# A change to a kernel

A Trainium2 kernel in raw Bass. Each change is traced through the code before it is run; then its result is given, and at the end why.

## The inputs

From the reference program:

~~~python
D_MODEL = 1024
BATCH = 1
SEQ = 512
DEPTH = 1
GRID_W = 64
WIN_H_MAX = 8
WIN_W = 16
ATTN_HEADS = 8
ATTN_HEAD_DIM = 64
ATTN_WIDTH = ATTN_HEADS * ATTN_HEAD_DIM
DN_HEADS = 4
DN_HEAD_DIM = 128
DN_WIDTH = DN_HEADS * DN_HEAD_DIM
DN_CONV = 5
DN_CHUNK = 64
D_MIX = ATTN_WIDTH + DN_WIDTH
IN_COLS = 3 * ATTN_WIDTH + 4 * DN_WIDTH + 4 * DN_HEADS
N_GROUPS = 8
EXPERTS_PER_GROUP = 8
N_EXPERTS = N_GROUPS * EXPERTS_PER_GROUP
TOP_K_IN_GROUP = 2
D_EXPERT = D_MODEL // 4
MOE_BLOCK = 256
EPS = 1e-6
ML_HEADS = 4
ML_HEAD_DIM = 256
ML_W = ML_HEADS * ML_HEAD_DIM
ML_CHUNK = 64
SC_W = D_MODEL
CONV_K = 3
SB_HEADS = 16
SB_HEAD_DIM = 64
SB_W = SB_HEADS * SB_HEAD_DIM
SB_BLOCK = 128
N_BRANCH = 3
D_FF = 4 * D_MODEL
SPLIT_SIZES = (ML_W, ML_W, ML_W, ML_W, ML_HEADS, ML_HEADS,
               SC_W, SC_W, SC_W,
               SB_W, SB_W, SB_W,
               D_MODEL, D_MODEL, D_MODEL)
N_IN = sum(SPLIT_SIZES)
_drawn_inputs = setup_inputs
def setup_inputs(seed=0):
    out = dict(first_inputs(seed))
    for name, value in second_inputs(seed + 1).items():
        if name != "x":
            out[name + "_2"] = value
    return out
def setup_inputs(seed=0):
    import zlib
    import numpy as np
    out = dict(_drawn_inputs(seed))
    spreads = {}
    factors = {'ln1_g': 2.751,
     'attn_q_norm_g': 3.846,
     'attn_k_norm_g': 4.367,
     'attn_out_norm_g': 11.996,
     'dn_out_norm_g': 5.118,
     'ln2_g': 3.954,
     'router_group_b': 6.877,
     'router_expert_b': 4.398,
     'ml_norm_g_2': 149.328,
     'norm_mlp_g_2': 10.296,
     'norm_final_g_2': 23.435,
     'conv_w_2': 2.881,
     'w_sc_proj_2': 2.892,
     'w_sb_proj_2': 4.328}
    for name, (base, spread) in spreads.items():
        noise = np.random.default_rng([zlib.crc32(name.encode()), seed]).standard_normal(out[name].shape)
        drawn = base * np.exp(spread * noise) if base else spread * noise
        out[name] = __import__('jax').numpy.asarray(drawn.astype(out[name].dtype))
    for name, factor in factors.items():
        out[name] = (out[name] * factor).astype(out[name].dtype)
    return out
~~~

## The kernel

This version passes the check below. Parts that the changes do not touch are left out, as marked.

~~~python
from contextlib import ExitStack
import numpy as np
import concourse.bass as bass
from concourse import mybir
F32 = mybir.dt.float32
F32R = mybir.dt.float32r
I32 = mybir.dt.int32
U32 = mybir.dt.uint32
ALU = mybir.AluOpType
ACT = mybir.ActivationFunctionType
X_AXIS = mybir.AxisListType.X
P = 128
T = 512
TT = T // P
D = 1024
KT = D // P
EPS = 1e-6
HA, DA = 8, 64
# ... lines 19 to 21 left out
HD, DD = 4, 128
CONV = 5
NG, EG = 8, 8
NE = NG * EG
DE = 256
SLOTS = 2 * T
BLK = 64
HM, DM = 4, 256
HS, DS = 16, 64
DFF = 4 * D
UNIT = 2048
UC = UNIT // KT
RAW = 4
SPLIT = 2
BIG = 1e30
# ... lines 37 to 55 left out
def build(nc, x_in, cols_in, rows_in, consts_in, bias_in, w_in, w_ab, w_out, w_router, w_gate, w_up, w_down,
          w_in2, w_gates2, w_ml, w_sc, w_sb, w_out2, w_up2, w_down2, gfin_in, out, upto=None, blk=BLK):
# ... lines 58 to 60 left out
    for i in range(3 * BANK):
        h = nc.alloc_semaphore(f"local{i}")
        holders[h.num] = h
    first_sem = min(holders)
    banks = [list(range(first_sem + b * BANK, first_sem + (b + 1) * BANK)) for b in range(3)]
    used = {}
    def local(name):
        k = len(stages)
        i = used.get(k, 0)
        used[k] = i + 1
        num = banks[k % 3][i]
        if num in holders:
            nc.release_semaphore(holders[num])
        holders[num] = nc.alloc_semaphore(name, num=num)
        return holders[num]
    def sem(name):
        return nc.alloc_semaphore(name)
# ... lines 78 to 83 left out
    o_b = o_a + 2 * KT * T * 4
    o_m = o_b + 2 * KT * T * 4
    o_p = o_m + KT * T * 4
    o_w = o_p + 4608
    end = 229344
    KB = 1024
    def at(name, offset, shape, dt=F32):
        size = int(np.prod(shape[1:])) * 4
        assert offset % 32 == 0 and offset + size <= end, (name, offset, size, end)
        return nc.alloc_sbuf_tensor_at(name, shape, dt, offset=offset)
# ... lines 94 to 103 left out
    act_hi = at("act_hi", o_a, [P, KT, T], F32R)
    act_lo = at("act_lo", o_a + 16 * KB, [P, KT, T], F32R)
    PS = nc.alloc_psum_tensor("PS", [P, 8, 512], F32)
    const = {n: consts[:, i, :] for i, n in enumerate(CONSTS)}
    ident, ones = const["ident"], const["ones"]
    def col(name, j=0):
        return cols[:, COLS[name] + j:COLS[name] + j + 1]
    def row(name, n):
        return rows[:, ROWS[name]:ROWS[name] + n]
    def middle(ap, n):
        return ap.rearrange("p (a f) -> p a f", a=1).broadcast_to([P, n, ap.shape[-1]])
    raw_full = [sem(f"raw_full{i}") for i in range(RAW)]
    hi_ready, lo_ready = sem("hi_ready"), sem("lo_ready")
    pe_unit = sem("pe_unit")
    evac = sem("evac")
    done = {n: sem(f"{n}_stage") for n in ("pe", "act", "dve", "pool")}
    steps = {n: sem(f"{n}_steps") for n in ("act", "dve", "pool")}
    passed = {n: sem(f"{n}_passed") for n in ("sp", "pe", "pool")}
    def pass_wait(eng, name):
        eng.sem_inc(passed[name], 1)
    s_load = sem("s_load")
    s_small = sem("s_small")
    small_uses = []
    s_out = sem("s_out")
    class Steps:
        def __init__(self, eng, name):
            self.eng, self.sem, self.n = eng, steps[name], 0
        def __call__(self, ins):
            ins.then_inc(self.sem, 1)
            self.n += 1
            return self.n
        def wait(self, n=None):
            self.eng.wait_ge(self.sem, self.n if n is None else n)
        def then(self, ins):
            self(ins)
            self.wait()
    class Stream:
        n = 0
        dense = 0
    def raw_slot(u):
        return u % RAW
    def load_unit(sp, u, u_reg, view, src):
        if isinstance(u_reg, int):
            if u_reg >= RAW:
                sp.wait_ge(lo_ready, u_reg - RAW + 1)
        else:
            sp.wait_ge(lo_ready, u_reg - (RAW - 1))
            pass_wait(sp, "sp")
        dst = raw[:, raw_slot(u), :]
        if view:
            dst = dst.rearrange(view[0], **view[1])
        sp.dma_start(dst, src).then_inc(raw_full[raw_slot(u)], 16)
# ... lines 156 to 163 left out
    def split_hi(act, u, u_reg, uses, wide=False):
# ... lines 165 to 172 left out
        act.wait_ge(raw_full[raw_slot(u)], uses * 16)
        nc.scalar.activation(parts(u, wide)[0], raw[:, raw_slot(u), :], ACT.Copy).then_inc(hi_ready, 1)
    def split_lo(dve, u, u_reg, wide=False):
        if isinstance(u_reg, int) and u_reg >= TOTAL["n"]:
            return
        dve.wait_ge(hi_ready, u_reg + 1)
        hi, lo = parts(u, wide)
        nc.vector.tensor_tensor(lo, raw[:, raw_slot(u), :], hi.bitcast(F32),
# ... lines 181 to 189 stand in the diff
            return 2 * (j % 2)
        def psum_of(j):
            b = PS[:, bank(j):bank(j) + 2, :]
            if modes[j] == "token":
                return b.rearrange("p b (t c) -> p (b t) c", c=UC)
            return b
        def sp_part(sp):
            for j, src in enumerate(sources):
                if j < loaded:
                    continue
                load_unit(sp, u0 + j, u0 + j, ("p (c n) -> p c n", dict(c=KT)), src.rearrange("(c p) n -> p c n", p=P))
        def pe_part(pe):
            for j in range(n):
                u = u0 + j
                pe.wait_ge(lo_ready, u + 1)
                if j >= 2:
                    pe.wait_ge(evac, e0 + j - 1)
# ... lines 207 to 220 stand in the diff
        def taker(eng, st, j):
            eng.wait_ge(pe_unit, u0 + j + 1)
            out_fn(eng, st, j, psum_of(j)).then_inc(evac, 1)
# ... lines 224 to 239 stand in the diff
        s_t = local(f"{tag}_t")
        def pe_part(pe):
            for c in range(n_c):
                for tt in range(TT):
                    last = nc.tensor.transpose(PS[:, c % 8, tt * P:(tt + 1) * P], src_tile(tt, c), ident)
                last.then_inc(s_t, 1)
        s_h = local(f"{tag}_h")
        def act_part(act, st):
            for c in range(n_c):
                act.wait_ge(s_t, c + 1)
                dst = dst_f32[:, c, :] if dst_f32 is not None else dst_hi[:, c, :]
                g = gain(c) if gain else 1.0
                nc.scalar.activation(dst, PS[:, c % 8, :], ACT.Copy, scale=g).then_inc(s_h, 1)
        def dve_part(dve, st):
            if dst_f32 is not None:
                return
            for c in range(n_c):
                dve.wait_ge(s_h, c + 1)
                g = gain(c) if gain else 1.0
                nc.vector.scalar_tensor_tensor(dst_lo[:, c, :], PS[:, c % 8, :], g, dst_hi[:, c, :].bitcast(F32),
                                               ALU.mult, ALU.subtract)
        add_stage(pe=pe_part, act=act_part, dve=dve_part)
    def normalise(tag, src, dst, ss, inv, width, scratch, eps_scale=None, extra=1.0):
# ... lines 263 to 269 left out
        def act_part(act, st):
            for i in range(chunks):
                if few:
                    if i < 2:
                        nc.scalar.activation(sc[:, i, :], src[:, i, :], ACT.Square, accum_out=ss[:, i:i + 1]).then_inc(s_sq, 1)
                else:
                    nc.scalar.activation(sc[:, i * gc:(i + 1) * gc, :], src[:, i * gc:(i + 1) * gc, :], ACT.Square).then_inc(s_sq, 1)
            act.wait_ge(s_var, 1)
            nc.scalar.activation(inv, ss, ACT.Sqrt).then_inc(s_std, 1)
        def dve_part(dve, st):
# ... lines 280 to 288 left out
            st.wait()
# ... lines 290 to 299 left out
        add_stage(act=act_part, dve=dve_part)
    xv = x_in.rearrange("o (t p) d -> p (o t) d", p=P)
    o_w2 = o_w
    attn_bias = at("attn_bias", o_w + 8 * KB, [P, HA, KROWS, GW])
# ... lines 304 to 306 left out
    stat_b = at("stat_b", o_w + 128, [P, 32])
    def first_sp(sp):
        for tt in range(TT):
            sp.dma_start(x[:, tt, :], xv[:, tt, :]).then_inc(s_load, 16)
        sp.dma_start(consts[:, :, :], consts_in).then_inc(s_load, 16)
        sp.dma_start(cols[:, :], cols_in).then_inc(s_load, 16)
# ... lines 313 to 320 stand in the diff
            split_hi(act, u, u, 1)
    def first_dve(dve, st):
        dve.wait_ge(s_load, 7 * 16)
        for u in range(SPLIT):
            split_lo(dve, u, u)
    add_stage(sp=first_sp, act=first_act, dve=first_dve, pe=lambda pe: pe.wait_ge(s_load, 7 * 16), pool=first_pool)
    normalise("n1", x[:, :, :], xn[:, :, :], stat_a[:, 0:TT], stat_b[:, 0:TT], D, sq_b[:, :])
    transposes("t1", lambda tt, c: xn[:, tt, c * P:(c + 1) * P], lambda c: col("ln1", c))
# ... lines 329 to 346 left out
    def attention():
# ... lines 348 to 358 left out
        def pe_part(pe):
# ... lines 360 to 390 left out
        def act_part(act, st):
            def copy(u):
# ... lines 393 to 395 left out
                nc.scalar.activation(probT[:, u % 2, :, :].rearrange("p a b -> p (a b)"), PS[:, 2 + u % 2, :], ACT.Copy).then_inc(s_pts, 1)
# ... lines 397 to 405 left out
        def dve_part(dve, st):
# ... lines 407 to 415 left out
            for u in range(N):
# ... lines 417 to 421 left out
                st.then(nc.vector.tensor_tensor_reduce(
                    out=logit[:, u % 2, :], in0=PS[:, u % 2, :],
                    in1=attn_bias[:, h, k0:k0 + GH, :].rearrange("p r c -> p (r c)"),
                    scale=1.0, scalar=-3e38, op0=ALU.add, op1=ALU.max, accum_out=mx[:, u:u + 1]))
# ... lines 426 to 429 left out
        add_stage(pe=pe_part, act=act_part, dve=dve_part)
# ... lines 431 to 434 left out
    normalise("nao", o_tok[:, :, :], attn_n[:, :, :], stat_q[:, 0, 0:TT], stat_q[:, 1, 0:TT], 512, sq_o[:, :])
    transposes("tao", lambda tt, c: attn_n[:, tt, c * P:(c + 1) * P], lambda c: col("attn_out", c), n_c=4, dst_f32=mix)
    conv_in = at("conv_in", o_b, [P, 12, T + CONV - 1])
    z_tok = at("z_tok", o_w, [P, TT, 512])
    ab_w = at("ab_w", o_b + 25 * KB, [P, KT, 16])
    ab_wh = at("ab_wh", o_b + 25 * KB + 512, [P, KT, 16], F32R)
# ... lines 441 to 450 stand in the diff
            act.wait_ge(s_small, landed)
            nc.scalar.activation(w_hi[:, :, :], w_f32[:, :, :], ACT.Copy).then_inc(s_wh, 1)
        def dve_part(dve, st):
# ... lines 454 to 476 stand in the diff
    bexp = at("bexp", o_s + 640, [P, TT, 8])
    t_a = at("t_a", o_s + 768, [P, TT, 8])
    t_b = at("t_b", o_s + 896, [P, TT, 8])
    t_c = at("t_c", o_s + 1024, [P, TT, 8])
    glast = at("glast", o_s + 1152, [P, 8, TT])
    eglast = at("eglast", o_s + 1280, [P, 8, TT])
# ... lines 483 to 524 stand in the diff
    dv_tok = at("dv_tok", o_a + 16 * KB, [P, TT, 512])
    def to_tokens():
        s_t, s_c = local("dt_t"), local("dt_c")
        def pe_part(pe):
            for kind in range(3):
                for tt in range(TT):
                    u = kind * TT + tt
                    if u >= 8:
                        pe.wait_ge(s_c, u - 7)
                    for h in range(HD):
                        last = nc.tensor.transpose(PS[:, u % 8, h * DD:(h + 1) * DD], conv_o[:, kind * HD + h, tt * P:(tt + 1) * P], ident)
                    last.then_inc(s_t, 1)
        def act_part(act, st):
            for u in range(3 * TT):
                act.wait_ge(s_t, u + 1)
                dst = (dq_tok, dk_tok, dv_tok)[u // TT]
                nc.scalar.activation(dst[:, u % TT, :], PS[:, u % 8, :], ACT.Copy).then_inc(s_c, 1)
        add_stage(pe=pe_part, act=act_part)
# ... lines 543 to 553 left out
    KK = at("KK", o_w + 8 * KB, [P, HD, T])
    KQ = at("KQ", o_w + 16 * KB, [P, HD, T])
    dn_o = at("dn_o", o_a, [P, TT, 512])
    def grams():
        s_g, s_gc = local("gr_g"), local("gr_gc")
        def pe_part(pe):
            for b, (rhs) in enumerate((dkT, dqT)):
                for h in range(HD):
                    for tt in range(TT):
# ... lines 563 to 565 left out
                        bank = (4 * b + h) % 6
# ... lines 567 to 572 left out
        def act_part(act, st):
            for b in range(8):
                act.wait_ge(s_g, b + 1)
                dst = (KK, KQ)[b // 4]
                nc.scalar.activation(dst[:, b % 4, :], PS[:, b % 6, :], ACT.Copy).then_inc(s_gc, 1)
        def dve_part(dve, st):
            dve.wait_ge(s_g, 9)
            nc.vector.tensor_copy(gc[:, :, :], PS[:, 6, 0:TT * 8].rearrange("p (t n) -> p t n", n=8))
        add_stage(pe=pe_part, act=act_part, dve=dve_part)
# ... lines 582 to 602 left out
    def delta_batch(d, pair):
# ... lines 604 to 612 left out
        I = None
# ... lines 614 to 631 left out
        def pe_part(pe):
# ... lines 633 to 671 left out
        def take(eng, st, who, s, hb):
            products, takers, banks = STEPS[s]
            eng.wait_ge(s_mm, 2 * s + hb + 1)
            for (by, dst, how), b in zip(takers, banks):
                if by != who:
                    continue
                ps = PS[:, 3 * hb + b, :]
# ... lines 679 to 688 left out
        def pool_part(pool, st):
# ... lines 690 to 711 left out
        def dve_part(dve, st):
# ... lines 713 to 715 left out
            for hb in range(2):
# ... lines 717 to 719 left out
                for tt in range(TT):
                    ps = PS[:, 6 + hb, tt * P:(tt + 1) * P]
# ... lines 722 to 744 left out
            for n, tt in enumerate(order):
                for hb in range(2):
                    if n:
                        dve.wait_ge(s_pv, 2 * (n - 1) + hb + 1)
                        nc_v.tensor_tensor(vnew[:, hb, :], u_m[:, hb, tt, :], PS[:, 3 * hb, 0:P], ALU.subtract).then_inc(s_vn, 1)
                    else:
                        nc_v.tensor_copy(vnew[:, hb, :], u_m[:, hb, tt, :]).then_inc(s_vn, 1)
                for hb in range(2):
# ... lines 753 to 759 left out
                    dst = dn_o[:, tt, h * DD:(h + 1) * DD]
                    if d == 0:
                        nc_v.tensor_copy(dst, PS[:, 3 * hb + 1, 0:P]).then_inc(s_oo, 1)
                    else:
                        nc_v.tensor_tensor(dst, dst, PS[:, 3 * hb + 1, 0:P], ALU.add).then_inc(s_oo, 1)
        add_stage(pool=pool_part, pe=pe_part, act=act_part, dve=dve_part)
    def beta_exp():
        s_e = local("be_e")
        def act_part(act, st):
            nc.scalar.activation(t_a[:, :, :], gc[:, :, :], ACT.Exp).then_inc(s_e, 1)
        def dve_part(dve, st):
            dve.wait_ge(s_e, 1)
            nc.vector.tensor_tensor(bexp[:, :, :], t_a[:, :, :], beta[:, :, :], ALU.mult)
        add_stage(act=act_part, dve=dve_part)
# ... lines 774 to 781 left out
    def gate_z():
        s_z = local("gz")
        def act_part(act, st):
            nc.scalar.activation(dn_z[:, :, :], z_tok[:, :, :], ACT.Silu).then_inc(s_z, 1)
        def dve_part(dve, st):
            dve.wait_ge(s_z, 1)
            nc.vector.tensor_tensor(dn_n[:, :, :], dn_n[:, :, :], dn_z[:, :, :], ALU.mult)
        add_stage(act=act_part, dve=dve_part)
# ... lines 790 to 792 left out
    def split_into(tag, src, hi, lo):
        s_h = local(f"{tag}_h")
        def act_part(act, st):
            for c in range(0, KT, 2):
                nc.scalar.activation(hi[:, c:c + 2, :], src[:, c:c + 2, :], ACT.Copy).then_inc(s_h, 1)
        def dve_part(dve, st):
            for c in range(0, KT, 2):
                dve.wait_ge(s_h, c // 2 + 1)
                nc.vector.tensor_tensor(lo[:, c:c + 2, :], src[:, c:c + 2, :], hi[:, c:c + 2, :].bitcast(F32), ALU.subtract)
        add_stage(act=act_part, dve=dve_part)
    split_into("smix", mix, act_hi, act_lo)
    def residual_out(eng, st, j, ps):
        s = slice((j % 4) * UC, (j % 4 + 1) * UC)
        return nc.vector.tensor_tensor(x[:, :, s], x[:, :, s], ps, ALU.add)
    dense("wout", slabs(w_out, 0, 4), "token", residual_out, "dve")
    xn2 = at("xn2", o_w, [P, TT, D])
    sq_m = at("sq_m", o_b, [P, TT * D])
    o_r = o_w + 36 * KB
    stat_m = at("stat_m", o_r, [P, 2, TT])
    normalise("n2", x[:, :, :], xn2[:, :, :], stat_m[:, 0, :], stat_m[:, 1, :], D, sq_m[:, :])
    transposes("t2", lambda tt, c: xn2[:, tt, c * P:(c + 1) * P], lambda c: col("ln2", c))
    NR = NG + NE
    r_w = at("r_w", o_b, [P, KT, NR])
# ... lines 816 to 822 stand in the diff
    both = at("both", o_b + 13 * KB, [P, TT, NE])
    tmp64 = at("tmp64", o_b + 14 * KB, [P, TT, NE])
    table = at("table", o_b + 15 * KB, [P, KOV, NE])
    pos = at("pos", o_b + 31 * KB, [P, TT, NE])
    r8 = at("r8", o_m, [P, 10, TT, 8])
    r1 = at("r1", o_m + 2 * KB, [P, 12, TT])
# ... lines 829 to 836 left out
    def route():
        s_i, s_e0, s_e1, s_c, s_p = local("rt_i"), local("rt_e0"), local("rt_e1"), local("rt_c"), local("rt_p")
# ... lines 839 to 844 left out
        def pool_part(pool, st):
            nc.gpsimd.iota(iota[:, :], pattern=[[1, SLOTS]], base=0, channel_multiplier=0,
                           allow_small_or_imprecise_dtypes=True).then_inc(s_i, 1)
        def act_part(act, st):
            act.wait_ge(s_e0, 1)
            nc.scalar.activation(eg, tmp8, ACT.Exp).then_inc(s_e1, 1)
            act.wait_ge(s_e0, 2)
            nc.scalar.activation(e21, den, ACT.Exp).then_inc(s_e1, 1)
        def dve_part(dve, st):
# ... lines 854 to 864 left out
            V.tensor_tensor(tmp8, G, bc8(gmax), ALU.subtract).then_inc(s_e0, 1)
# ... lines 866 to 875 left out
            V.tensor_tensor(den, v2, v1, ALU.subtract).then_inc(s_e0, 1)
# ... lines 877 to 885 left out
            st.wait()
            V.tensor_tensor(both[:, :, :], onehot[:, 0, :, :], onehot[:, 1, :, :], ALU.add).then_inc(s_c, 1)
            dve.wait_ge(s_p, 1)
# ... lines 889 to 917 left out
        def pe_part(pe):
# ... lines 919 to 927 left out
        add_stage(pool=pool_part, act=act_part, dve=dve_part, pe=pe_part)
# ... lines 929 to 934 left out
    def select():
        s_h = local("sl_h")
        def act_part(act, st):
            for tt in range(TT):
                nc.scalar.activation(tok_hi[:, tt, :], xn2[:, tt, :], ACT.Copy).then_inc(s_h, 1)
        def dve_part(dve, st):
            for tt in range(TT):
                st.then(nc.vector.tensor_scalar(sel_t[:, tt % 2, :], iota[:, :], dest[:, 0, tt:tt + 1], None, ALU.is_equal))
                st(nc.vector.scalar_tensor_tensor(sel[:, tt, :], iota[:, :], dest[:, 1, tt:tt + 1], sel_t[:, tt % 2, :],
                                                  ALU.is_equal, ALU.add))
            for tt in range(TT):
                dve.wait_ge(s_h, tt + 1)
                nc.vector.tensor_tensor(tok_lo[:, tt, :], xn2[:, tt, :], tok_hi[:, tt, :].bitcast(F32), ALU.subtract)
        add_stage(act=act_part, dve=dve_part)
    select()
    def sort_tokens():
        s_b, s_e = local("so_b"), local("so_e")
        def pool_part(pool, st):
            nc.gpsimd.memset(sorted_h[:, :, SLOTS:SLOTS + blk], 0.0)
        def pe_part(pe):
# ... lines 955 to 963 left out
        def act_part(act, st):
            for u in range(2 * KT):
                c, half = divmod(u, 2)
                act.wait_ge(s_b, u + 1)
                nc.scalar.activation(sorted_h[:, c, half * 512:(half + 1) * 512], PS[:, u % 8, :], ACT.Copy,
                                     scale=col("ln2_i", c)).then_inc(s_e, 1)
        add_stage(pool=pool_part, pe=pe_part, act=act_part)
# ... lines 971 to 983 left out
        u0 = wide_from["u"] = Stream.n
        Stream.n += 3 * NE
        assert u0 % SPLIT == 0 and 3 * NE % WIDE == 0
        s_z, s_stat, s_silu, s_hid, s_tr, s_hh, s_hl = (local("ex_" + n) for n in ("z", "stat", "silu", "hid", "tr", "hh", "hl"))
# ... lines 988 to 1015 left out
        last = At(NE // BODY, 0)
# ... lines 1017 to 1165 left out
        add_stage(sp=sp_part, pool=pool_part, pe=pe_part, act=act_part, dve=dve_part)
# ... lines 1167 to 1173 left out
    def extra_blocks():
# ... lines 1175 to 1183 left out
        def sp_part(sp):
# ... lines 1185 to 1204 left out
        def pool_part(pool, st):
# ... lines 1206 to 1210 left out
        def pe_part(pe):
# ... lines 1212 to 1233 left out
        def act_part(act, st):
            def body(k):
                act.wait_ge(s_gu, k + 2)
                nc.scalar.activation(ov_g[0:blk, :], PS[0:blk, 0, 0:DE], ACT.Silu).then_inc(s_si, 1)
                act.wait_ge(s_tr, k + 1)
                nc.scalar.activation(ov_hT[:, :, 0:blk], PS[:, 2, 0:2 * blk].rearrange("p (j n) -> p j n", j=2), ACT.Copy).then_inc(s_ht, 1)
            each(act, body)
        def dve_part(dve, st):
            def body(k):
                dve.wait_ge(s_si, k + 1)
                nc.vector.tensor_tensor(ov_h[0:blk, :], ov_g[0:blk, :], PS[0:blk, 0, DE:2 * DE], ALU.mult).then_inc(s_hi2, 1)
                dve.wait_ge(s_dn, k + 2)
                dve.wait_ge(s_yo, k + 1)
                nc.vector.tensor_copy(ov_y[0:blk, :].rearrange("p (a b) -> p a b", a=2), PS[0:blk, 3:5, :]).then_inc(s_y, 1)
            each(dve, body)
        stage_no = len(stages)
        add_stage(sp=sp_part, pool=pool_part, pe=pe_part, act=act_part, dve=dve_part)
# ... lines 1251 to 1253 left out
    def combine():
        s_gather, s_go = sem("cb_g"), sem("cb_go")
        def sp_part(sp):
            sp.drain().then_inc(s_go, 1)
        def pool_part(pool, st):
# ... lines 1259 to 1267 left out
        def dve_part(dve, st):
            dve.wait_ge(s_gather, 2 * TT * 16)
            dve.wait_ge(s_gd, 1)
            for tt in range(TT):
                for k in range(2):
                    st.then(nc.vector.scalar_tensor_tensor(x[:, tt, :], y_rows[:, k, tt, :], gates[:, k, tt:tt + 1], x[:, tt, :],
                                                           ALU.mult, ALU.add))
        s_gd = sem("cb_gd")
        add_stage(sp=sp_part, pool=pool_part, dve=dve_part)
    combine()
    C_Q, C_K, C_V, C_O = 0, 1024, 2048, 3072
    C_SCB = 4 * D + 2 * HM
    C_SCC, C_SCU, C_SBQ, C_SBK, C_SBV, C_GML, C_GSC, C_GSB = (C_SCB + D * i for i in range(1, 9))
# ... lines 1281 to 1290 left out
    VA = DM + 1
    v_aug = at("v_aug", o_w, [P, TT, HM, VA])
    o_so = o_w + (TT * HM * VA * 4 + 31) // 32 * 32
    so = at("so", o_so, [P, TT, D])
    Rb = at("Rb", o_so + 16 * KB, [P, HM, T])
    o_ms = o_so + 24 * KB
    gt = at("gt", o_ms, [P, TT, 8])
    lf = at("lf", o_ms + 128, [P, TT, HM])
    lt = at("lt", o_ms + 192, [P, TT, HM])
    ucol = at("ucol", o_ms + 256, [P, TT, HM])
    emcol = at("emcol", o_ms + 320, [P, TT, HM])
    rlast = at("rlast", o_ms + 384, [P, TT, HM])
    wst = at("wst", o_ms + 448, [P, TT, HM])
    stat_y = at("stat_y", o_ms + 512, [P, 2, 16])
    den_s = at("den_s", o_ms + 640, [P, 4])
# ... lines 1306 to 1312 stand in the diff
            return nc.scalar.activation((mq, mk)[k][:, 2 * j:2 * j + 2, :], ps, ACT.Copy)
        if k == 2:
            return nc.scalar.activation(v_aug[:, :, j, 0:DM], ps, ACT.Copy)
        return nc.scalar.activation(so[:, :, j * DM:(j + 1) * DM], ps, ACT.Sigmoid)
    dense("ml", slabs(w_in2, C_Q, 16), ["feature"] * 8 + ["token"] * 8, ml_out, "act", loaded=RAW)
    ri = at("ri", o_a, [P, T])
# ... lines 1319 to 1324 left out
    def ml_rows():
        s_a, s_e, s_l, s_t, s_r, s_b, s_f, s_on = (local("mr_" + n) for n in ("a", "e", "l", "t", "r", "b", "f", "on"))
        def pool_part(pool, st):
            nc.gpsimd.memset(v_aug[:, :, :, DM:VA], 1.0).then_inc(s_on, 1)
        def dve_part(dve, st):
            V = nc.vector
            st.then(V.tensor_tensor(gt[:, :, :], gt[:, :, :], middle(row("b_if", 8), TT), ALU.add))
            V.scalar_tensor_tensor(lt[:, :, :], gt[:, :, HM:2 * HM], -1.0, gt[:, :, HM:2 * HM], ALU.mult, ALU.max).then_inc(s_a, 1)
# ... lines 1333 to 1335 left out
            V.scalar_tensor_tensor(lf[:, :, :], gt[:, :, HM:2 * HM], 0.0, lt[:, :, :], ALU.min, ALU.subtract).then_inc(s_l, 1)
# ... lines 1337 to 1342 left out
            V.tensor_tensor(rm[0:HM, :], rcum[0:HM, :], rR[0:HM, :], ALU.add).then_inc(s_r, 1)
# ... lines 1344 to 1350 left out
            V.tensor_tensor(wst[:, :, :], ucol[:, :, :], rlast[:, :, :], ALU.subtract).then_inc(s_r, 1)
        def act_part(act, st):
            act.wait_ge(s_a, 1)
            nc.scalar.activation(lt[:, :, :], lt[:, :, :], ACT.Exp, scale=-1.0).then_inc(s_e, 1)
            act.wait_ge(s_e, 1)
            nc.scalar.activation(lt[:, :, :], lt[:, :, :], ACT.Ln, bias=1.0).then_inc(s_e, 1)
            act.wait_ge(s_b, 2)
            for h in range(HM):
                nc.scalar.activation(Rb[:, h, :], PS[:, 2 + h, :], ACT.Copy).then_inc(s_f, 1)
            act.wait_ge(s_r, 2)
            nc.scalar.activation(wst[:, :, :], wst[:, :, :], ACT.Exp)
            nc.scalar.activation(emcol[:, :, :], emcol[:, :, :], ACT.Exp, scale=-1.0)
        def pe_part(pe):
# ... lines 1364 to 1368 left out
            pe.wait_ge(s_r, 1)
# ... lines 1370 to 1376 left out
        add_stage(pool=pool_part, dve=dve_part, act=act_part, pe=pe_part)
    ml_rows()
    def ml_keys():
        s_t, s_c = local("mk_t"), local("mk_c")
        def pe_part(pe):
# ... lines 1382 to 1388 left out
        def act_part(act, st):
            for u in range(TT * HM):
                tt, h = divmod(u, HM)
                act.wait_ge(s_t, u + 1)
                nc.scalar.activation(kw[:, tt, h * DM:(h + 1) * DM], PS[:, u % 8, 0:DM], ACT.Copy, scale=wst[:, tt, h:h + 1]).then_inc(s_c, 1)
        add_stage(pe=pe_part, act=act_part)
# ... lines 1395 to 1400 left out
    def ml_pair(pair):
# ... lines 1402 to 1404 left out
        def pe_part(pe):
# ... lines 1406 to 1430 left out
        def act_part(act, st):
            for hb, h in enumerate(heads):
                for c in range(1, TT):
                    i = nc.scalar.activation(abc[:, hb, c - 1, :], Rb[:, h, c * P:(c + 1) * P], ACT.Exp, scale=-1.0, bias=rlast[:, c - 1, h:h + 1])
                i.then_inc(s_ex, 1)
                act.wait_ge(s_wi, hb + 1)
                nc.scalar.activation(flat(sT, hb), flat(sT, hb), ACT.Exp, scale=-1.0).then_inc(s_ex, 1)
        def dve_part(dve, st):
# ... lines 1439 to 1451 left out
            for c in range(TT):
                if c < TT - 1:
                    for hb, h in enumerate(heads):
# ... lines 1455 to 1457 left out
                        for k in range(2):
                            ps = PS[:, 4 + 2 * hb + k, 0:VA]
# ... lines 1460 to 1472 left out
        add_stage(pe=pe_part, act=act_part, dve=dve_part)
    ml_pair(0)
    ml_pair(1)
    y_hi = at("y_hi", o_b, [P, KT, T], F32R)
    y_lo = at("y_lo", o_b + 16 * KB, [P, KT, T], F32R)
    merged = at("merged", o_m, [P, KT, T])
    sig_w = at("sig_w", o_w, [P, KT, T])
# ... lines 1480 to 1482 left out
    transposes("ty", lambda tt, c: y_tok[:, tt, c * P:(c + 1) * P], lambda c: col("ml", c), dst_hi=y_hi, dst_lo=y_lo)
    hidden("h2b", "mix2")
    def sigmoid_to(dst):
        return lambda eng, st, j, ps: nc.scalar.activation(dst[:, 2 * j:2 * j + 2, :], ps, ACT.Sigmoid)
    def merge_with(sig, first):
        def out_fn(dve, st, j, ps):
            s = slice(2 * j, 2 * j + 2)
            if first:
                return nc.vector.tensor_tensor(merged[:, s, :], sig[:, s, :], ps, ALU.mult)
# ... lines 1492 to 1528 stand in the diff
    zl = at("zl", o_w + 32 * KB, [P, 2, NZ])
    OFF = {0: 512, 1: 1024, 2: 896}
    def later(j):
        return slice(OFF[j], OFF[j] + T - (j + 1) * P)
    def block_of(j, tt):
        a = j * P if tt == j else OFF[j] + (tt - j - 1) * P
        return slice(a, a + P)
    def stick():
        s_z, s_zc, s_zd, s_ab, s_e, s_ln, s_sp, s_suf, s_arg, s_A, s_av, s_y = (
            local("sb_" + n) for n in ("z", "zc", "zd", "ab", "e", "ln", "sp", "suf", "arg", "A", "av", "y"))
# ... lines 1539 to 1544 left out
        def pe_part(pe):
# ... lines 1546 to 1586 left out
        def act_part(act, st):
            def copy(h):
# ... lines 1589 to 1591 left out
                nc.scalar.activation(z_of(h)[:, T:NZ], zps[:, T:NZ], ACT.Copy).then_inc(s_zc, 1)
# ... lines 1593 to 1618 left out
        def dve_part(dve, st):
# ... lines 1620 to 1646 left out
        add_stage(pe=pe_part, act=act_part, dve=dve_part)
# ... lines 1648 to 1655 left out
    def mlp():
        u0 = Stream.n
# ... lines 1658 to 1672 left out
        def sp_part(sp):
            def body(c):
                for j in range(8):
                    s, u, _ = num(c, j)
                    if j < 4:
                        src = w_up2[:, bass.ds(c * D + j * UC, UC)].rearrange("(c p) n -> p c n", p=P)
                    else:
                        src = w_down2[bass.ds(c * D, D), (j - 4) * UC:(j - 3) * UC].rearrange("(c p) n -> p c n", p=P)
# ... lines 1681 to 1750 left out
        add_stage(sp=sp_part, pe=pe_part, act=act_part, dve=dve_part)
# ... lines 1752 to 1756 left out
    add_stage(pool=lambda pool, st: pool.dma_start(gfin[:, :], gfin_in).then_inc(s_gf, 16))
# ... lines 1758 to 1761 left out
        for tt in range(TT):
            nc.vector.tensor_tensor(xn3[:, tt, :], xn3[:, tt, :], gfin[:, :], ALU.mult).then_inc(s_fin, 1)
    def final_sp(sp):
        for tt in range(TT):
# ... lines 1766 to 1768 left out
    add_stage(dve=final_dve, sp=final_sp)
# ... lines 1770 to 1844 left out
    bias = np.where(inside[:, None, None, :], table, f(-BIG)).astype(f)
    w_in, w_in2 = np.asarray(a["w_in"][0]), np.asarray(a["w_in_2"][0])
# ... lines 1847 to 1857 left out
def kernel(**inputs):
# ... lines 1859 to 1862 left out
    args = [nc.dram_tensor(f"in_{n}", v.shape, F32, kind="ExternalInput").ap() for n, v in arrays.items()]
    args.append(nc.dram_tensor("out_y", (1, T, D), F32, kind="ExternalOutput").ap())
# ... lines 1865 to 1867 left out
~~~

## The check

Each version is built for the chip and then run in the instruction-level simulator with its race detector on. The run must end, and the outputs must be finite and agree with the reference within bounds. A version can fail by a data race, a semaphore race, a deadlock, NaN or inf, wrong values, a read of memory that it has not written, or a refusal by the build. The simulator fills memory that was never written with NaN and refuses most reads of bytes that still belong to an earlier tile.

## Change 1, to the kernel above

~~~diff
--- before.py
+++ after.py
@@ -181,9 +181,9 @@
                                 ALU.subtract).then_inc(lo_ready, 1)
     def add_stage(**parts):
         stages.append(parts)
-    def dense(tag, sources, mode, out_fn, by, acc_hi=act_hi, acc_lo=act_lo, loaded=0):
+    def dense(tag, sources, mode, out_fn, by, acc_hi=act_hi, acc_lo=act_lo, loaded=0, act_also=None, dve_also=None, pool_part=None):
         u0, e0, n = Stream.n, Stream.dense, len(sources)
-        modes = mode if isinstance(mode, list) else [mode] * n
+        modes, bys, acc_his, acc_los = (v if isinstance(v, list) else [v] * n for v in (mode, by, acc_hi, acc_lo))
         Stream.n += n
         Stream.dense += n
         def bank(j):
@@ -207,14 +207,15 @@
                 h = whi[:, u % SPLIT, :].rearrange("p (c n) -> p c n", c=KT)
                 l = wlo[:, u % SPLIT, :].rearrange("p (c n) -> p c n", c=KT)
                 ps = psum_of(j)
+                a_hi, a_lo = acc_his[j], acc_los[j]
                 for m in range(2 if modes[j] == "feature" else TT):
                     for c in range(KT):
                         if modes[j] == "feature":
                             s = slice(m * P, m * P + P)
-                            three = ((h[:, c, s], acc_hi[:, c, :]), (h[:, c, s], acc_lo[:, c, :]), (l[:, c, s], acc_hi[:, c, :]))
+                            three = ((h[:, c, s], a_hi[:, c, :]), (h[:, c, s], a_lo[:, c, :]), (l[:, c, s], a_hi[:, c, :]))
                         else:
                             s = slice(m * P, m * P + P)
-                            three = ((acc_hi[:, c, s], h[:, c, :]), (acc_hi[:, c, s], l[:, c, :]), (acc_lo[:, c, s], h[:, c, :]))
+                            three = ((a_hi[:, c, s], h[:, c, :]), (a_hi[:, c, s], l[:, c, :]), (a_lo[:, c, s], h[:, c, :]))
                         for k, (a, b) in enumerate(three):
                             last = nc.tensor.matmul(ps[:, m, :], a, b, start=(c == 0 and k == 0), stop=(c == KT - 1 and k == 2))
                 last.then_inc(pe_unit, 1)
@@ -224,16 +225,20 @@
         def act_part(act, st):
             for j in range(n):
                 u = u0 + j
-                if by == "act":
+                if bys[j] == "act":
                     taker(act, st, j)
                 split_hi(act, u + 2, u + 2, (u + 2) // RAW + 1)
+                if act_also:
+                    act_also(act, st, j, e0 + j + 1)
         def dve_part(dve, st):
             for j in range(n):
                 u = u0 + j
-                if by == "dve":
+                if bys[j] == "dve":
                     taker(dve, st, j)
                 split_lo(dve, u + 2, u + 2)
-        add_stage(sp=sp_part, pe=pe_part, act=act_part, dve=dve_part)
+                if dve_also:
+                    dve_also(dve, st, j, e0 + j + 1)
+        add_stage(sp=sp_part, pe=pe_part, act=act_part, dve=dve_part, **({"pool": pool_part} if pool_part else {}))
     def slabs(w, c0, n):
         return [w[:, c0 + UC * j:c0 + UC * (j + 1)] for j in range(n)]
     def transposes(tag, src_tile, gain, n_c=KT, dst_hi=act_hi, dst_lo=act_lo, dst_f32=None, src_step=1):
@@ -313,8 +318,9 @@
         sp.dma_start(rows[:, :], rows_in).then_inc(s_load, 16)
     s_bias = sem("s_bias")
     def first_pool(pool, st):
+        pool.wait_ge(s_load, 7 * 16)
+        pool.wait_ge(raw_full[RAW - 1], 16)
         pool.dma_start(attn_bias[:, :, :, :], bias_in).then_inc(s_bias, 16)
-        pool.wait_ge(s_load, 7 * 16)
     def first_act(act, st):
         act.wait_ge(s_load, 7 * 16)
         for u in range(SPLIT):
@@ -441,10 +447,10 @@
     ab_wl = at("ab_wl", o_b + 26 * KB, [P, KT, 16], F32R)
     o_s = o_w + 36 * KB
     ab = at("ab", o_s, [P, TT, 16])
-    def small_product(tag, w_dram, w_f32, w_hi, w_lo, n, dst, bank=6):
+    def small_product(tag, w_dram, w_f32, w_hi, w_lo, w_rows, n, dst):
         small_uses.append(tag)
         landed = len(small_uses) * 16
-        s_wh, s_wl, s_p = local(f"{tag}_wh"), local(f"{tag}_wl"), local(f"{tag}_p")
+        s_wh, s_wl, s_p, s_r = local(f"{tag}_wh"), local(f"{tag}_wl"), local(f"{tag}_p"), local(f"{tag}_r")
         def pool_part(pool, st):
             pool.dma_start(w_f32[:, :, :], w_dram).then_inc(s_small, 16)
         def act_part(act, st):
@@ -454,23 +460,26 @@
             dve.wait_ge(s_wh, 1)
             nc.vector.tensor_tensor(w_lo[:, :, :], w_f32[:, :, :], w_hi[:, :, :].bitcast(F32), ALU.subtract).then_inc(s_wl, 1)
             dve.wait_ge(s_p, 1)
-            nc.vector.tensor_copy(dst, PS[:, bank, 0:TT * n].rearrange("p (t n) -> p t n", n=n))
+            nc.vector.tensor_copy(w_rows[0:n, :], PS[0:n, 7, :]).then_inc(s_r, 1)
+            dve.wait_ge(s_p, 2)
+            nc.vector.tensor_copy(dst, PS[:, 6, 0:TT * n].rearrange("p (t n) -> p t n", n=n))
         def pe_part(pe):
             pe.wait_ge(s_wl, 1)
+            for c in range(KT):
+                for k, (a, b) in enumerate(((act_hi, w_hi), (act_hi, w_lo), (act_lo, w_hi))):
+                    last = nc.tensor.matmul(PS[0:n, 7, :], b[:, c, :], a[:, c, :], start=(c == 0 and k == 0), stop=(c == KT - 1 and k == 2))
+            last.then_inc(s_p, 1)
+            pe.wait_ge(s_r, 1)
             for tt in range(TT):
-                s = slice(tt * P, tt * P + P)
-                for c in range(KT):
-                    for k, (a, b) in enumerate(((act_hi, w_hi), (act_hi, w_lo), (act_lo, w_hi))):
-                        last = nc.tensor.matmul(PS[:, bank, tt * n:(tt + 1) * n], a[:, c, s], b[:, c, :],
-                                                start=(c == 0 and k == 0), stop=(c == KT - 1 and k == 2))
+                last = nc.tensor.transpose(PS[:, 6, tt * n:(tt + 1) * n], w_rows[0:n, tt * P:(tt + 1) * P], ident[0:n, 0:n])
             last.then_inc(s_p, 1)
         add_stage(pool=pool_part, act=act_part, dve=dve_part, pe=pe_part)
-    small_product("ab", w_ab, ab_w, ab_wh, ab_wl, 16, ab[:, :, :])
+    ab_rows = at("ab_rows", o_b + 27 * KB, [P, T])
+    small_product("ab", w_ab, ab_w, ab_wh, ab_wl, ab_rows, 16, ab[:, :, :])
     def dn_out_fn(eng, st, j, ps):
         if j < 6:
             return nc.scalar.activation(conv_in[:, 2 * j:2 * j + 2, 2:2 + T], ps, ACT.Copy)
         return nc.scalar.activation(z_tok[:, :, (j - 6) * UC:(j - 5) * UC], ps, ACT.Copy)
-    dense("dn", slabs(w_in, 3 * HA * DA, 8), ["feature"] * 6 + ["token"] * 2, dn_out_fn, "act")
     g = at("g", o_s + 256, [P, TT, 8])
     beta = at("beta", o_s + 384, [P, TT, 8])
     gc = at("gc", o_s + 512, [P, TT, 8])
@@ -483,42 +492,51 @@
     kdsc = at("kdsc", o_s + 1408, [P, 8, TT])
     stat_d = at("stat_d", o_s + 1536, [P, 4, 16])
     rates = at("rates", o_s + 1792, [P, 8])
-    conv_t = at("conv_t", o_w + 32 * KB, [P, 2, T])
     conv_o = at("conv_o", o_w + 8 * KB, [P, 12, T])
-    s_pads = local("pads")
     def conv_stage():
-        s_c, s_silu, s_g0, s_g1 = local("cv_c"), local("cv_silu"), local("cv_g0"), local("cv_g1")
+        s_pads, s_c, s_g0, s_g1 = local("pads"), local("cv_c"), local("cv_g0"), local("cv_g1")
         def pool_part(pool, st):
             nc.gpsimd.memset(conv_in[:, :, 0:2], 0.0)
             nc.gpsimd.memset(conv_in[:, :, T + 2:T + 4], 0.0).then_inc(s_pads, 1)
-        def dve_part(dve, st):
-            st.then(nc.vector.tensor_tensor(t_a[:, :, :], ab[:, :, 0:8], middle(row("dt_bias", 8), TT), ALU.add))
-            nc.vector.scalar_tensor_tensor(t_b[:, :, :], t_a[:, :, :], -1.0, t_a[:, :, :], ALU.mult, ALU.max).then_inc(s_g0, 1)
-            dve.wait_ge(s_pads, 1)
-            for j in range(12):
-                t = conv_t[:, j % 2, :]
-                if j >= 2:
-                    dve.wait_ge(s_silu, j - 1)
-                st.then(nc.vector.tensor_scalar(t, conv_in[:, j, 0:T], col("conv", j * CONV), None, ALU.mult))
-                for w in range(1, CONV):
-                    i = nc.vector.scalar_tensor_tensor(t, conv_in[:, j, w:w + T], col("conv", j * CONV + w), t, ALU.mult, ALU.add)
+        def convolve(dve, st, j):
+            tiles = (2 * j, 2 * j + 1)
+            for i in tiles:
+                st(nc.vector.tensor_scalar(conv_o[:, i, :], conv_in[:, i, 0:T], col("conv", i * CONV), None, ALU.mult))
+            for w in range(1, CONV):
+                for i in tiles:
+                    st.wait(st.n - 1)
+                    last = nc.vector.scalar_tensor_tensor(conv_o[:, i, :], conv_in[:, i, w:w + T], col("conv", i * CONV + w),
+                                                          conv_o[:, i, :], ALU.mult, ALU.add)
                     if w < CONV - 1:
-                        st.then(i)
-                i.then_inc(s_c, 1)
-            dve.wait_ge(s_g1, 4)
-            st.then(nc.vector.scalar_tensor_tensor(t_c[:, :, :], t_a[:, :, :], 0.0, t_c[:, :, :], ALU.max, ALU.add))
-            nc.vector.scalar_tensor_tensor(g[:, :, :], t_c[:, :, :], -1.0, middle(rates[:, :], TT), ALU.mult, ALU.mult)
-        def act_part(act, st):
-            act.wait_ge(s_g0, 1)
-            nc.scalar.activation(rates[:, :], row("a_log", 8), ACT.Exp).then_inc(s_g1, 1)
-            nc.scalar.activation(t_c[:, :, :], t_b[:, :, :], ACT.Exp, scale=-1.0).then_inc(s_g1, 1)
-            act.wait_ge(s_g1, 2)
-            nc.scalar.activation(t_c[:, :, :], t_c[:, :, :], ACT.Ln, bias=1.0).then_inc(s_g1, 1)
-            nc.scalar.activation(beta[:, :, :], ab[:, :, 8:16], ACT.Sigmoid).then_inc(s_g1, 1)
-            for j in range(12):
-                act.wait_ge(s_c, j + 1)
-                nc.scalar.activation(conv_o[:, j, :], conv_t[:, j % 2, :], ACT.Silu).then_inc(s_silu, 1)
-        add_stage(pool=pool_part, dve=dve_part, act=act_part)
+                        st(last)
+                    else:
+                        last.then_inc(s_c, 1)
+        def dve_also(dve, st, j, left):
+            if j == 0:
+                st.then(nc.vector.tensor_tensor(t_a[:, :, :], ab[:, :, 0:8], middle(row("dt_bias", 8), TT), ALU.add))
+                nc.vector.scalar_tensor_tensor(t_b[:, :, :], t_a[:, :, :], -1.0, t_a[:, :, :], ALU.mult, ALU.max).then_inc(s_g0, 1)
+                dve.wait_ge(s_pads, 1)
+            elif j <= 6:
+                dve.wait_ge(evac, left - 1)
+                convolve(dve, st, j - 1)
+            else:
+                dve.wait_ge(s_g1, 4)
+                st.then(nc.vector.scalar_tensor_tensor(t_c[:, :, :], t_a[:, :, :], 0.0, t_c[:, :, :], ALU.max, ALU.add))
+                nc.vector.scalar_tensor_tensor(g[:, :, :], t_c[:, :, :], -1.0, middle(rates[:, :], TT), ALU.mult, ALU.mult)
+        def act_also(act, st, j, left):
+            if j == 0:
+                act.wait_ge(s_g0, 1)
+                nc.scalar.activation(rates[:, :], row("a_log", 8), ACT.Exp).then_inc(s_g1, 1)
+                nc.scalar.activation(t_c[:, :, :], t_b[:, :, :], ACT.Exp, scale=-1.0).then_inc(s_g1, 1)
+                act.wait_ge(s_g1, 2)
+                nc.scalar.activation(t_c[:, :, :], t_c[:, :, :], ACT.Ln, bias=1.0).then_inc(s_g1, 1)
+                nc.scalar.activation(beta[:, :, :], ab[:, :, 8:16], ACT.Sigmoid).then_inc(s_g1, 1)
+            elif j >= 2:
+                for i in (2 * (j - 2), 2 * (j - 2) + 1):
+                    act.wait_ge(s_c, i + 1)
+                    nc.scalar.activation(conv_o[:, i, :], conv_o[:, i, :], ACT.Silu)
+        dense("dn", slabs(w_in, 3 * HA * DA, 8), ["feature"] * 6 + ["token"] * 2, dn_out_fn, "act",
+              act_also=act_also, dve_also=dve_also, pool_part=pool_part)
     conv_stage()
     dq_tok = at("dq_tok", o_a, [P, TT, 512])
     dk_tok = at("dk_tok", o_a + 8 * KB, [P, TT, 512])
@@ -816,7 +834,8 @@
     r_wh = at("r_wh", o_b + 3 * KB, [P, KT, NR], F32R)
     r_wl = at("r_wl", o_b + 6 * KB, [P, KT, NR], F32R)
     lg = at("lg", o_b + 9 * KB, [P, TT, NR])
-    small_product("router", w_router, r_w, r_wh, r_wl, NR, lg[:, :, :])
+    r_rows = at("r_rows", o_b + 12 * KB, [P, T])
+    small_product("router", w_router, r_w, r_wh, r_wl, r_rows, NR, lg[:, :, :])
     KOV = SLOTS // blk
     iota = at("iota", o_w + 32 * KB, [P, SLOTS])
     onehot = at("onehot", o_b + 11 * KB, [P, 2, TT, NE])
@@ -1306,7 +1325,8 @@
     g2w = at("g2w", o_so + 16 * KB, [P, KT, 8])
     g2h = at("g2h", o_so + 17 * KB, [P, KT, 8], F32R)
     g2l = at("g2l", o_so + 18 * KB, [P, KT, 8], F32R)
-    small_product("g2", w_gates2, g2w, g2h, g2l, 8, gt[:, :, :])
+    g2r = at("g2r", o_so + 19 * KB, [P, T])
+    small_product("g2", w_gates2, g2w, g2h, g2l, g2r, 8, gt[:, :, :])
     def ml_out(eng, st, j, ps):
         k, j = divmod(j, 4)
         if k < 2:
@@ -1492,37 +1512,54 @@
             st.then(nc.vector.tensor_tensor(sig[:, s, :], sig[:, s, :], ps, ALU.mult))
             return nc.vector.tensor_tensor(merged[:, s, :], merged[:, s, :], sig[:, s, :], ALU.add)
         return out_fn
-    dense("gml", slabs(w_in2, C_GML, 4), "feature", sigmoid_to(sig_w), "act")
-    dense("pml", slabs(w_ml, 0, 4), "feature", merge_with(sig_w, True), "dve", y_hi, y_lo)
     sc_c = at("sc_c", o_w, [P, KT, T])
     sc_z = at("sc_z", o_w + 16 * KB, [P, KT, T + 2])
-    dense("scc", slabs(w_in2, C_SCC, 4), "feature",
-          lambda eng, st, j, ps: nc.scalar.activation(sc_c[:, 2 * j:2 * j + 2, :], ps, ACT.Copy), "act")
-    dense("scu", slabs(w_in2, C_SCU, 4), "feature",
-          lambda eng, st, j, ps: nc.vector.tensor_tensor(sc_z[:, 2 * j:2 * j + 2, 2:2 + T], sc_c[:, 2 * j:2 * j + 2, :], ps, ALU.mult), "dve")
-    add_stage(pool=lambda pool, st: nc.gpsimd.memset(sc_z[:, :, 0:2], 0.0))
-    def scb_out(dve, st, j, ps):
-        V = nc.vector
-        for c in (2 * j, 2 * j + 1):
-            st.then(V.tensor_scalar(sc_c[:, c, :], sc_z[:, c, 0:T], col("conv2", 3 * c), None, ALU.mult))
-            for w in (1, 2):
-                st.then(V.scalar_tensor_tensor(sc_c[:, c, :], sc_z[:, c, w:w + T], col("conv2", 3 * c + w), sc_c[:, c, :], ALU.mult, ALU.add))
-        return V.tensor_tensor(sc_c[:, 2 * j:2 * j + 2, :], sc_c[:, 2 * j:2 * j + 2, :], ps, ALU.mult)
-    dense("scb", slabs(w_in2, C_SCB, 4), "feature", scb_out, "dve")
-    split_into("ssc", sc_c, y_hi, y_lo)
-    dense("gsc", slabs(w_in2, C_GSC, 4), "feature", sigmoid_to(sig_w), "act")
-    dense("psc", slabs(w_sc, 0, 4), "feature", merge_with(sig_w, False), "dve", y_hi, y_lo)
+    sig_sc = at("sig_sc", o_w + 16 * KB, [P, KT, T])
     bqT = at("bqT", o_w, [P, KT, T])
     bkT = at("bkT", o_w + 16 * KB, [P, KT, T])
     bv_tok = at("bv_tok", o_b, [P, TT, D])
     sig_b = at("sig_b", o_b + 16 * KB, [P, KT, T])
-    def sb_out(eng, st, j, ps):
-        k, j = divmod(j, 4)
-        if k < 2:
-            return nc.scalar.activation((bqT, bkT)[k][:, 2 * j:2 * j + 2, :], ps, ACT.Copy, scale=(DS ** -0.5, 1.0)[k])
-        return nc.scalar.activation(bv_tok[:, :, j * UC:(j + 1) * UC], ps, ACT.Copy)
-    dense("sb", slabs(w_in2, C_SBQ, 12), ["feature"] * 8 + ["token"] * 4, sb_out, "act")
-    dense("gsb", slabs(w_in2, C_GSB, 4), "feature", sigmoid_to(sig_b), "act")
+    def branches():
+        s_pad = local("br_pad")
+        parts_of = []
+        def part(w, c0, n, mode, by, fn, hi=act_hi, lo=act_lo):
+            parts_of.extend((src, mode, by, hi, lo, fn, j) for j, src in enumerate(slabs(w, c0, n)))
+        def two(j):
+            return slice(2 * j, 2 * j + 2)
+        def scb_out(dve, st, j, ps):
+            V = nc.vector
+            tiles = (2 * j, 2 * j + 1)
+            if j == 0:
+                dve.wait_ge(s_pad, 1)
+            for c in tiles:
+                st(V.tensor_scalar(sc_c[:, c, :], sc_z[:, c, 0:T], col("conv2", 3 * c), None, ALU.mult))
+            for w in (1, 2):
+                for c in tiles:
+                    st.wait(st.n - 1)
+                    st(V.scalar_tensor_tensor(sc_c[:, c, :], sc_z[:, c, w:w + T], col("conv2", 3 * c + w), sc_c[:, c, :], ALU.mult, ALU.add))
+            st.wait()
+            st.then(V.tensor_tensor(sc_c[:, two(j), :], sc_c[:, two(j), :], ps, ALU.mult))
+            st.then(V.tensor_copy(y_hi[:, two(j), :], sc_c[:, two(j), :]))
+            return V.tensor_tensor(y_lo[:, two(j), :], sc_c[:, two(j), :], y_hi[:, two(j), :].bitcast(F32), ALU.subtract)
+        def copy_to(dst, scale=1.0):
+            return lambda eng, st, j, ps: nc.scalar.activation(dst[:, two(j), :], ps, ACT.Copy, scale=scale)
+        part(w_in2, C_GML, 4, "feature", "act", sigmoid_to(sig_w))
+        part(w_ml, 0, 4, "feature", "dve", merge_with(sig_w, True), y_hi, y_lo)
+        part(w_in2, C_SCC, 4, "feature", "act", copy_to(sc_c))
+        part(w_in2, C_SCU, 4, "feature", "dve",
+             lambda eng, st, j, ps: nc.vector.tensor_tensor(sc_z[:, two(j), 2:2 + T], sc_c[:, two(j), :], ps, ALU.mult))
+        part(w_in2, C_SCB, 4, "feature", "dve", scb_out)
+        part(w_in2, C_GSC, 4, "feature", "act", sigmoid_to(sig_sc))
+        part(w_sc, 0, 4, "feature", "dve", merge_with(sig_sc, False), y_hi, y_lo)
+        part(w_in2, C_SBQ, 4, "feature", "act", copy_to(bqT, DS ** -0.5))
+        part(w_in2, C_SBK, 4, "feature", "act", copy_to(bkT))
+        part(w_in2, C_SBV, 4, "token", "act",
+             lambda eng, st, j, ps: nc.scalar.activation(bv_tok[:, :, j * UC:(j + 1) * UC], ps, ACT.Copy))
+        part(w_in2, C_GSB, 4, "feature", "act", sigmoid_to(sig_b))
+        sources, modes, bys, his, los, fns, js = (list(v) for v in zip(*parts_of))
+        dense("branches", sources, modes, lambda eng, st, j, ps: fns[j](eng, st, js[j], ps), bys, his, los,
+              pool_part=lambda pool, st: nc.gpsimd.memset(sc_z[:, :, 0:2], 0.0).then_inc(s_pad, 1))
+    branches()
     by_tok = at("by_tok", o_a, [P, TT, D])
     NZ = 1280
     zs = at("zs", o_a + 16 * KB, [P, 3, NZ])
~~~

### Trace

1. Hunks in order.
 - `dense` takes per-unit lists `modes`, `bys`, `acc_his`, `acc_los`, hooks `act_also`/`dve_also` and a `pool_part`. It touches PS banks 0-3, `evac`, `pe_unit`, `hi_ready`, `lo_ready`.
 - `first_pool` waits for `s_load` and `raw_full[RAW - 1]` before the bias DMA.
 - `small_product` multiplies into PS[0:n, 7, :], copies to `w_rows`, and transposes to bank 6. It adds `s_r` and `ab_rows`, `r_rows`, `g2r` of [P, 512].
 - The convolution moves into the "dn" dense. `conv_t` and `s_silu` go, and `conv_o` becomes the accumulator.
 - Eleven dense stages, the pad memset and `split_into("ssc")` become one dense of 44 units, "branches". It adds `sig_sc` and `s_pad`.

2. `first_pool`: can the new wait hang? `load_unit` for u = 3 has no `lo_ready` wait (`u_reg >= RAW` is false). `first_act` already needs units 0 and 1, which `first_sp` does not load, so SP must reach the later loads during stage 0. Unit 3 follows them with no wait inside `load_unit`. SP's stage code is left out, but nothing printed makes unit 3 depend on the pool.

3. `small_product` operands. The output is n partitions (16, 72, 8) by 512 fp32, which is one bank. The stationary operand is `b[:, c, :]` [128, n] and the moving one `a[:, c, :]` [128, 512]. The transposes take [n, 128] with `ident[0:n, 0:n]` and give [128, n]; the last ends at column 4*72 = 288, inside bank 6. DVE waits `s_p` 1 before reading bank 7, PE waits `s_r` 1 before reading `w_rows`, and DVE waits `s_p` 2 before reading bank 6. The chain is complete.

4. `small_product` space. `ab_rows` is o_b + 27..29 KB, after `ab_wl` at 26 KB + 512. `r_rows` is o_b + 12..14 KB; `lg` ends at 9 KB + 1152, while `onehot` and `both` overlap it but are used in the later `route` stage. `g2r` is o_so + 19..21 KB, under `Rb`, which `ml_rows` writes later. No live overlap appears.

5. "dn" order between ACT and DVE: is there a cycle? At j = 0 ACT issues taker 0, `split_hi(2)`, then waits `s_g0`. DVE issues `split_lo(2)` and then gives `s_g0`. At j = 1 DVE waits `evac >= left - 1` = e0 + 1, unit 0's copy, and convolves tiles 0 and 1. At j = 2 ACT waits `s_c` 1 and 2, after `split_hi(4)` was issued. At j = 7 ACT needs `s_c` 11 and 12, from `convolve(5)` at DVE j = 6, which waits `evac` e0 + 6. Each wait looks back, so there is no deadlock. The pads are covered by `dve.wait_ge(s_pads, 1)`.

6. `convolve` inside: does every in-place step wait for its own tile's previous step? Let `st.n` = a on entry.
 - The two `tensor_scalar` calls give a+1 (tile 0) and a+2 (tile 1).
 - w = 1: tile 0 waits a+1 and becomes a+3; tile 1 waits a+2 and becomes a+4.
 - w = 2: waits a+3 and a+4, giving a+5 and a+6.
 - w = 3: waits a+5 and a+6, giving a+7 and a+8.
 - w = 4, tile 0: `st.wait(st.n - 1)` is a+7, which is tile 0's w = 3. Correct. It then takes `last.then_inc(s_c, 1)`, not `st(last)`, so `st.n` stays a+8.
 - w = 4, tile 1: `st.wait(st.n - 1)` is again a+7. Tile 1's w = 3 write is a+8.

7. Does anything else order a+8 before tile 1's last step? Between them on DVE lies only tile 0's last instruction, and its `s_c` increment is not waited for by DVE. The last step reads and writes `conv_o[:, 2j+1, :]`, which a+8 writes. The Trainium skill's Vector engine page says that the drain does not make a same-engine read-after-write safe. It also says that one intervening DVE op removed the stale read in measurement, so the values may well come out right. It states no completion order that a detector could rely on, and it says AWS's compiler treats a same-engine read-after-write as needing a semaphore. The removed code used `st.then(i)` for every one of these steps. The access is unordered, in all six calls of `convolve`.

8. ACT's Silu: `s_c` i+1 for tiles 2(j-2) and 2(j-2)+1 matches the order of the increments, two per convolve. In place on `conv_o`, it is ordered by `s_c`. `conv_o` is 24 KB at o_w + 8 KB, ending at 32 KB, beside `z_tok`, which ends at 8 KB. That closes.

9. "branches", aliases. Unit 8 writes `sc_c[0:2]` over `sig_w[0:2]`, read at unit 4; PE waited `evac` e0 + 7 before unit 8. Unit 20 writes `sig_sc[0:2]`, bytes 0..4096 of o_w + 16 KB, while unit 19 may still read `sc_z[6:8]`, bytes 12336..16448: disjoint. Unit 23 reaches 12288..16384, after PE waited for unit 21's `lo_ready`, issued on DVE behind taker 19. `y_hi` is rewritten from unit 16, after PE read it in units 4-7, and read again from unit 24.

10. `scb_out` waits. Every step uses `st(...)`, so w = 2 tile 1 waits exactly its own w = 1. `st.wait()` then covers both. The fault of step 6 is absent here.

11. `evac` with two producers. DVE's evacuation of unit 7 and ACT's of unit 8 are not ordered with each other, since PE's unit 8 needs only e0 + 7. PE's unit 9 wait for e0 + 8 could in value be met by unit 8. The preceding `pe.wait_ge(lo_ready, u + 1)` needs `split_lo(9)`, issued on DVE after taker 7, so bank reuse is safe. The increments remain unordered with each other, in a much later stage.

12. Weighing. The missing wait on a+8 is present on every schedule and is met in "dn", long before "branches". The `evac` order ranks second. Values would probably be right, so the expected report is the race detector's, on `conv_o` between two DVE instructions.

Verdict before the run: it fails with a data race (chance of passing: 6 in 100).

### Result

The version failed with a data race.

~~~text
RaceCondition: Single-core race (core 0)
READ(conv_o_102) without proper synchronization with prior op WRITE(conv_o_102) which is DVE instruction #175, but this READ is only synchronized with DVE instructions through #174.
Prior Instruction I-15092 : DVE TensorScalarPtr wait:S[dve_steps]>=66 out=[dt.float32@conv_o_102_set+512:[[6144, 128], [1, 512]]] in=[dt.float32@conv_in_83_set+519:[[6192, 128], [1, 512]], dt.float32@cols_54_set+63:[[139, 128], [1, 1]], dt.float32@conv_o_102_set+512:[[6144, 128], [1, 512]]] op0=AluOpType.mult reverse0=False op1=AluOpType.add reverse1=False apply_transpose=False is_tensor_scalar_addr=False is_scalar_tensor_tensor=True is_tensor_tensor_scan=False negate_second_output=False  update:S[dve_steps]++1
Current Instruction I-15096 : DVE TensorScalarPtr wait:S[dve_steps]>=67 out=[dt.float32@conv_o_102_set+512:[[6144, 128], [1, 512]]] in=[dt.float32@conv_in_83_set+520:[[6192, 128], [1, 512]], dt.float32@cols_54_set+64:[[139, 128], [1, 1]], dt.float32@conv_o_102_set+512:[[6144, 128], [1, 512]]] op0=AluOpType.mult reverse0=False op1=AluOpType.add reverse1=False apply_transpose=False is_tensor_scalar_addr=False is_scalar_tensor_tensor=True is_tensor_tensor_scan=False negate_second_output=False  update:S[cv_c]++1
~~~

## Trying a fix

Step 7 found it: the READ is DVE instruction #176, tile 1's last step, waiting `dve_steps` 67; the WRITE, #174's successor #175, brings 68. Each tile needs its own count. Step 11's unordered `evac` increments also remain where takers change from DVE to ACT; `taker` can wait for the earlier increments.

~~~diff
--- before.py
+++ after.py
@@ -221,4 +221,6 @@
                 last.then_inc(pe_unit, 1)
         def taker(eng, st, j):
+            if j and bys[j] != bys[j - 1]:
+                eng.wait_ge(evac, e0 + j)
             eng.wait_ge(pe_unit, u0 + j + 1)
             out_fn(eng, st, j, psum_of(j)).then_inc(evac, 1)
@@ -501,13 +503,14 @@
         def convolve(dve, st, j):
             tiles = (2 * j, 2 * j + 1)
+            latest = {}
             for i in tiles:
-                st(nc.vector.tensor_scalar(conv_o[:, i, :], conv_in[:, i, 0:T], col("conv", i * CONV), None, ALU.mult))
+                latest[i] = st(nc.vector.tensor_scalar(conv_o[:, i, :], conv_in[:, i, 0:T], col("conv", i * CONV), None, ALU.mult))
             for w in range(1, CONV):
                 for i in tiles:
-                    st.wait(st.n - 1)
+                    st.wait(latest[i])
                     last = nc.vector.scalar_tensor_tensor(conv_o[:, i, :], conv_in[:, i, w:w + T], col("conv", i * CONV + w),
                                                           conv_o[:, i, :], ALU.mult, ALU.add)
                     if w < CONV - 1:
-                        st(last)
+                        latest[i] = st(last)
                     else:
                         last.then_inc(s_c, 1)
~~~

Tile 1's last step now waits a+8; the earlier waits keep their values. At each change of engine the new wait counts units 0 to j-1, so unit j's `evac` increment follows them. It closes no cycle: the other engine takes unit j-1 before it needs anything the waiting engine issues from unit j on. No space or semaphore is added. Left-out stage code or a value error in the merged stage could still fail. Chance of passing: 80 in 100.

The patched version passed the check.

The patch cures the fault: every in-place step of `convolve` waits for its own tile. The patch was not tried on a chip. The pass does not show that the `evac` hunk, which was not tried alone, was needed; that hunk gives up overlapping unit 8's copy with unit 7's evacuation. From ACT to DVE its wait is redundant: `split_lo` already waits for `hi_ready`. "the READ is DVE instruction #176" is false: the message gives the READ no number, and tile 0's last step comes between.

## Why change 1 failed

The deciding rule is the message's: an in-place step on DVE must be synchronised with the write of the same bytes before it, also when that write is DVE's own. The old loop kept it with `st.then` on the `tensor_scalar` and on w = 1 to 3, which waited at once.

The Trainium skill's Vector engine page measured that one intervening DVE op removes the stale read, and tile 0's w = 4 step stands between. Whether a chip would go wrong is therefore unclear, and it was not tried.

The trace in hindsight. The forecast of the trace was right. Steps 6 and 7 decided it.

Step 1 is false: "Eleven dense stages" should be nine `dense` calls removed; eleven is the number of new `part` calls, and 44 units is right. Step 7 is false: "`st.then(i)` for every one of these steps" held only for w = 1 to 3; w = 4 used `i.then_inc(s_c, 1)`.

Step 2 rested on left-out lines. Bank and buffer safety in steps 9 and 11 leans on DVE queue order. No run reported a semaphore race on `evac`. In the printed lines, ACT's increment for unit 8 is ordered neither after PE's wait for e0 + 8 nor after DVE's increment for unit 7, which that wait counts. Units 20 and 28 repeat the change from DVE to ACT. The patched version orders each such increment after the earlier ones with a wait in `taker`.

To carry over. When in-place chains on one engine are interleaved and each waits for a count relative to the latest, check the last round by hand: a step that increments another semaphore leaves the count behind and shifts the next wait to the wrong chain.
